# A change to a kernel

A Trainium2 kernel in Tile for eight cores. Each change is traced through the code before it is run; then its result is given, and at the end why.

## The inputs

From the reference program:

~~~python
D_MODEL = 1024
BATCH = 1
SEQ = 2048
DEPTH = 1
ATTN_HEADS = 4
ATTN_HEAD_DIM = 64
ATTN_V_DIM = 2 * ATTN_HEAD_DIM
ATTN_WIDTH = ATTN_HEADS * ATTN_V_DIM
QK_COLS = ATTN_HEADS * 2 * ATTN_HEAD_DIM
Q_BLOCK = 128
CONV_CHANNELS = D_MODEL // 2
CONV_WIDTH = 31
N_BRANCHES = 2
IN_COLS = 2 * QK_COLS + ATTN_WIDTH + 2 * CONV_CHANNELS + N_BRANCHES * D_MODEL
N_GROUPS = 4
EXPERTS_PER_GROUP = 8
N_EXPERTS = N_GROUPS * EXPERTS_PER_GROUP
EXPERT_FF = D_MODEL // 2
TOP_K = 2
MOE_BLOCK = 128
PLE_DIM = 256
EPS = 1e-6
kernel_name = "hybrid_diffattn_conformer_hmoe_block"
~~~

The reference program's inputs, by name, type and shape, before any split over the cores:

~~~text
x: bfloat16 [1, 2048, 1024]
p: bfloat16 [1, 1, 2048, 256]
norm_mix: bfloat16 [1, 1024]
w_in: bfloat16 [1, 1024, 4608]
b_conv_in: bfloat16 [1, 1024]
b_gate: bfloat16 [1, 2048]
q_norm: bfloat16 [1, 2, 64]
k_norm: bfloat16 [1, 2, 64]
lambda_q1: bfloat16 [1, 64]
lambda_k1: bfloat16 [1, 64]
lambda_q2: bfloat16 [1, 64]
lambda_k2: bfloat16 [1, 64]
subln: bfloat16 [1, 128]
w_attn_out: bfloat16 [1, 512, 1024]
conv_w: bfloat16 [1, 31, 512]
conv_b: bfloat16 [1, 512]
conv_ln_g: bfloat16 [1, 512]
conv_ln_b: bfloat16 [1, 512]
w_conv_out: bfloat16 [1, 512, 1024]
b_conv_out: bfloat16 [1, 1024]
w_o: bfloat16 [1, 1024, 1024]
norm_ffn: bfloat16 [1, 1024]
w_router_group: bfloat16 [1, 1024, 4]
b_router_group: bfloat16 [1, 4]
w_router_expert: bfloat16 [1, 1024, 32]
b_router_expert: bfloat16 [1, 32]
w1: bfloat16 [1, 32, 1024, 512]
w3: bfloat16 [1, 32, 1024, 512]
w2: bfloat16 [1, 32, 512, 1024]
norm_ple: bfloat16 [1, 1024]
w_ple_gate: bfloat16 [1, 1024, 1024]
b_ple_gate: bfloat16 [1, 1024]
w_ple_proj: bfloat16 [1, 256, 1024]
~~~

## The kernel

This version passes the check below. Parts that the changes do not touch are left out, as marked.

~~~python
import contextlib
import concourse.bass as bass
import concourse.tile as tile
from concourse import mybir
BF = mybir.dt.bfloat16
F16 = mybir.dt.float16
F32 = mybir.dt.float32
I32 = mybir.dt.int32
ALU = mybir.AluOpType
AF = mybir.ActivationFunctionType
AX = mybir.AxisListType
RG = [list(range(8))]
EPS = 1e-6
BIG = 1.0e30
NBMAX = 11
NBFAST = 5
# ... lines 17 to 20 left out
def kernel(tc, ins, outs):
    nc = tc.nc
    V, S, G, T, SY = nc.vector, nc.scalar, nc.gpsimd, nc.tensor, nc.sync
    st = contextlib.ExitStack()
    def dbg(name, ap):
        if DBG is not None:
            DBG(tc, name, ap)
    def pool(name, bufs=1, side=None):
        return st.enter_context(tc.sbuf_pool(name=name, bufs=bufs, side=side))
    P = pool("persist", side="left")
    small = pool("small", bufs=2, side="left")
    mm_pool = st.enter_context(tc.psum_pool(name="mm", bufs=2))
    def mm(shape, dt=F32, tag="mm"):
        return mm_pool.tile(shape, dt, name=tag, tag=tag)
    x_in = ins["x"]
    w_in = ins["w_in"][0].rearrange("(k p) n -> p k n", p=128)
    pid_sy = SY.partition_id()
# ... lines 38 to 41 left out
    ident_h = P.tile([128, 128], F16, name="ident_h")
    ident_b = P.tile([128, 128], BF, name="ident_b")
    for t_ in (ident_h, ident_b):
        G.memset(t_[:], 0.0)
        G.affine_select(out=t_[:], in_=t_[:], pattern=[[-1, 128]], compare_op=ALU.not_equal, fill=1.0, base=0, channel_multiplier=1)
    mask_q = P.tile([128, 128], BF, name="mask_q")
    G.memset(mask_q[:], 0.0)
    G.affine_select(out=mask_q[:], in_=mask_q[:], pattern=[[-1, 128]], compare_op=ALU.is_ge, fill=-BIG, base=0, channel_multiplier=1)
    mask_k = P.tile([128, 128], BF, name="mask_k")
    G.memset(mask_k[:], 0.0)
    G.affine_select(out=mask_k[:], in_=mask_k[:], pattern=[[1, 128]], compare_op=ALU.is_ge, fill=-BIG, base=0, channel_multiplier=-1)
# ... lines 53 to 58 left out
    G.affine_select(out=tri[:], in_=tri[:], pattern=[[-1, 128]], compare_op=ALU.is_ge, fill=1.0, base=0, channel_multiplier=1)
# ... lines 60 to 74 left out
    V.tensor_scalar(out=hmask[:], in0=iota8[:, bass.ds(pid_v, 1)], scalar1=1.0, scalar2=None, op0=ALU.min)
    def rsqrt(src, n, where=None):
        where = where or small
# ... lines 78 to 80 left out
        V.tensor_scalar(out=ti[:], in0=src.bitcast(I32), scalar1=1, scalar2=None, op0=ALU.arith_shift_right)
        V.tensor_scalar(out=y[:].bitcast(I32), in0=ti[:], scalar1=-1.0, scalar2=float(0x5F3759DF), op0=ALU.mult, op1=ALU.add)
        for _ in range(2):
# ... lines 84 to 88 left out
    def mean_rstd(ss, n, inv):
        v = small.tile([128, n], F32, name="mr", tag=f"mr{n}")
        V.tensor_scalar(out=v[:], in0=ss, scalar1=inv, scalar2=EPS, op0=ALU.mult, op1=ALU.add)
        return rsqrt(v[:], n)
    def col_load(name, src, n):
        t_ = P.tile([128, n], BF, name=name + "_b")
        SY.dma_start(out=t_[:], in_=src)
        f = P.tile([128, n], F32, name=name)
        V.tensor_copy(out=f[:], in_=t_[:])
        return f
    def opened(name, bufs=1, side="right"):
        es = contextlib.ExitStack()
        return es, es.enter_context(tc.sbuf_pool(name=name, bufs=bufs, side=side))
    As, A = opened("a")
    LWs, LW = opened("lw")
    Ks, K_ = opened("kq")
    AWs, AW = opened("aw", bufs=2)
    E2s, E2 = opened("e2")
    E3s, E3 = opened("e3")
    E1s, E1 = opened("e1")
    xo = P.tile([128, 2, 1024], BF, name="xo")
    xh = E2.tile([128, 1024], BF, name="xh")
    SY.dma_start(out=xo[:], in_=x_in[0].rearrange("(b s p) d -> p s b d", b=2, p=128)[:, bass.ds(pid_sy, 1), :, :].rearrange("p s b d -> p (s b) d"))
    g_mix = col_load("g_mix", ins["norm_mix"][0].rearrange("(k p) -> p k", p=128), 8)
    SY.dma_start(out=xh[0:32, :], in_=x_in[0][bass.ds(halo_sy, 32), :])
    SY.dma_start(out=xh[32:64, :], in_=x_in[0][bass.ds(pid_sy * 128 + 992, 32), :])
    wqkv = E1.tile([128, 8, 1536], BF, name="wqkv")
    for j in (2, 0, 1):
        for q in range(2):
            SY.dma_start(out=wqkv[:, 4 * q : 4 * q + 4, 512 * j : 512 * j + 512], in_=w_in[:, 4 * q : 4 * q + 4, 512 * j : 512 * j + 512])
    w_c = LW.tile([128, 8, 1024], BF, name="w_c", tag="wbig")
    for q in range(4):
        SY.dma_start(out=w_c[:, 2 * q : 2 * q + 2, :], in_=w_in[:, 2 * q : 2 * q + 2, 1536:2560])
# ... lines 122 to 124 left out
    for b in range(2):
        G.memset(VV[b][:, :, 128:129], 1.0)
    aG = [A.tile([128, 8, 128], F16, name=f"aG{b}") for b in range(2)]
    wAll = [P.tile([128, 8, 32], F16, name=f"wAll{b}") for b in range(2)]
    tAll = [nc.dram_tensor(f"tAll{b}", [1024, 1024], F16) for b in range(2)]
    recv = [nc.dram_tensor(f"recv{b}", [1024, 1024], BF) for b in range(2)]
    yd = [nc.dram_tensor(f"yd{b}", [1024, 1024], BF) for b in range(2)]
    oAll = [nc.dram_tensor(f"oAll{b}", [1024, 1024], BF) for b in range(2)]
    CCs = contextlib.ExitStack()
    cc = CCs.enter_context(tc.collective(replica_groups=RG, shared_outs=[t_[:] for t_ in QA + KA + VV + aG + wAll] + [t_[:, :] for t_ in tAll + recv + oAll], sems=12))
    sems = list(cc.sems)
    def exchange(dst, src, acq, **pat):
        sm = sems.pop(0)
        inc = cc.remote_dma_broadcast_einops(dst, src, remote_sem=sm, **pat)
        cc.wait_inc(sm, inc, acquire=[acq])
    gqb = P.tile([128, 2, 2, 64], BF, name="gqb")
    SY.dma_start(out=gqb[:, 0], in_=ins["q_norm"][0:1].to_broadcast([128, 2, 64]))
    SY.dma_start(out=gqb[:, 1], in_=ins["k_norm"][0:1].to_broadcast([128, 2, 64]))
    gqk = P.tile([128, 2, 64], F32, name="gqk")
    V.scalar_tensor_tensor(out=gqk[:], in0=gqb[:, 0], scalar=0.125, in1=gqb[:, 1], op0=ALU.mult, op1=ALU.mult)
    uP = E2.tile([128, 2, 8, 128], F16, name="uP")
    uH = E2.tile([128, 8, 64], F16, name="uH")
    xg = E1.tile([128, 2, 2, 8, 128], F16, name="xg")
    rq = P.tile([128, 2], F32, name="rq")
    eq = P.tile([128, 2], F32, name="eq")
    gb8 = g_mix[:].unsqueeze(2)
    for b in (0, 1, 2):
        pp = 64 if b == 2 else 128
        src = xh[0:64, :] if b == 2 else xo[:, b, :]
# ... lines 154 to 160 stand in the diff
        if b < 2:
            u = E1.tile([128, 1024], F16, name="u", tag="u", bufs=2)
            r2 = small.tile([128, 2], F32, name="r2", tag="r2")
            V.tensor_scalar(out=r2[:, 1:2].bitcast(I32), in0=ms[:].bitcast(I32), scalar1=1, scalar2=None, op0=ALU.arith_shift_right)
            V.tensor_scalar(out=r2[:, 0:1].bitcast(I32), in0=r2[:, 1:2].bitcast(I32), scalar1=-1.0, scalar2=float(0x5F3759DF), op0=ALU.mult, op1=ALU.add)
            V.tensor_scalar(out=r2[:, 0:1].bitcast(I32), in0=r2[:, 0:1].bitcast(I32), scalar1=0x7F800000, scalar2=None, op0=ALU.bitwise_and)
            V.tensor_scalar(out=u[:], in0=src, scalar1=r2[:, 0:1], scalar2=None, op0=ALU.mult)
            pt = mm([128, 8, 128], F16)
            for k in range(8):
                T.transpose(pt[:, k, :], in_=u[:, k * 128 : (k + 1) * 128], identity=ident_h[:])
            V.tensor_tensor(out=xg[:, b, 0], in0=pt[:], in1=gb8.to_broadcast([128, 8, 128]), op=ALU.mult)
            x32 = E1.tile([128, 8, 128], F32, name="x32", tag="x32")
            V.tensor_tensor(out=x32[:], in0=pt[:], in1=gb8.to_broadcast([128, 8, 128]), op=ALU.mult)
# ... lines 174 to 181 left out
        u = E1.tile([128, 1024], F16, name="u", tag="u", bufs=2)
        V.tensor_scalar(out=u[0:pp, :], in0=src, scalar1=r[0:pp, :], scalar2=None, op0=ALU.mult)
        pt = mm([128, 8, 128], F16)
        for k in range(8):
            T.transpose(pt[:, k, 0:pp], in_=u[0:pp, k * 128 : (k + 1) * 128], identity=ident_h[0:pp, 0:pp])
        dst = uH if b == 2 else uP[:, b]
        V.tensor_tensor(out=dst[:], in0=pt[:, :, 0:pp], in1=gb8.to_broadcast([128, 8, pp]), op=ALU.mult)
    for b in range(2):
        raw = E1.tile([128, 2, 8, 64], F32, name="raw", tag="raw")
        for c in (2, 0, 1):
            pv = mm([128, 512], tag="s2" if c == 2 else "s1")
            nl = 1 if c == 2 else 2
            for l in range(nl):
                for k in range(8):
                    T.matmul(pv[:], lhsT=xg[:, b, l, k, :], rhs=wqkv[:, k, c * 512 : (c + 1) * 512], start=(l == 0 and k == 0), stop=(l == nl - 1 and k == 7))
            if c < 2:
                S.activation(out=raw[:, c], in_=pv[:].rearrange("p (s d) -> p s d", d=64), func=AF.Copy)
            else:
                vs = E1.tile([128, 4, 2, 128], F16, name="vs", tag="vs")
                for m in range(2):
                    S.activation(out=vs[:, :, m, :], in_=pv[:].rearrange("p (h v) -> p h v", h=4), func=AF.Copy, scale=rq[:, b : b + 1])
        sq = E1.tile([128, 16, 64], F16, name="sq", tag="sq")
        rawf = raw[:].rearrange("p c s d -> p (c s) d")
        S.activation(out=sq[:], in_=rawf, func=AF.Square, scale=0.25)
        ssq = small.tile([128, 16], F32, name="ssq", tag="ssq")
        V.tensor_reduce(out=ssq[:], in_=sq[:], axis=AX.X, op=ALU.add)
        V.tensor_scalar(out=ssq[:], in0=ssq[:], scalar1=0.25, scalar2=eq[:, b : b + 1], op0=ALU.mult, op1=ALU.add)
        rs = rsqrt(ssq[:], 16)
        V.tensor_tensor(out=rawf, in0=rawf, in1=rs[:].unsqueeze(2).to_broadcast([128, 16, 64]), op=ALU.mult)
# ... lines 211 to 213 left out
        V.tensor_tensor(out=rq_, in0=rq_, in1=gqk[:].rearrange("p m d -> p (m d)").unsqueeze(1).to_broadcast([128, 4, 128]), op=ALU.mult)
        V.tensor_copy(out=t1[:, :, 0, :], in_=raw[:, 0])
        S.activation(out=t1[:, :, 1, :], in_=raw[:, 1], func=AF.Copy)
        S.activation(out=t2[:, :, 0, :], in_=raw[:, 1], func=AF.Copy)
        V.tensor_tensor(out=t2[:, :, 1, :], in0=raw[:, 0], in1=t1[:, :, 0, :], op=ALU.subtract)
# ... lines 219 to 222 left out
        for tsrc, f in ((t1, f1), (t2, f2)):
            pt = mm([128, 8, 128], F16, tag="acc")
            for j in range(8):
                T.transpose(pt[:, j, :], in_=tsrc[:, j].rearrange("p m d -> p (m d)"), identity=ident_h[:])
            if f is f1:
                V.tensor_copy(out=f[:], in_=pt[:])
            else:
                S.activation(out=f[:], in_=pt[:], func=AF.Copy)
        sm = sems.pop(0)
        inc = 0
        for dst, src in (
            (QA[b][0:64], f1[0:64]),
            (KA[b][64:128], f1[64:128]),
            (KA[b][0:64], f2[0:64]),
            (QA[b][64:128], f2[64:128]),
            (VV[b][:, :, 0:128], vs[:].rearrange("p h m v -> p (h m) v")),
        ):
            inc += cc.remote_dma_broadcast_einops(dst, src, remote_sem=sm, rearrange="R p S f -> S p R f")
        cc.wait_inc(sm, inc, acquire=[QA[b][:], KA[b][:], VV[b][:]])
# ... lines 242 to 248 stand in the diff
    for j, n in enumerate(("lambda_q1", "lambda_k1", "lambda_q2", "lambda_k2")):
        SY.dma_start(out=lamv[:, j, :], in_=ins[n][0:1, :].to_broadcast([128, 64]))
    lprod = P.tile([128, 2, 64], F32, name="lprod")
    V.tensor_tensor(out=lprod[:], in0=lamv[:, 0::2, :], in1=lamv[:, 1::2, :], op=ALU.mult)
    lsum = P.tile([128, 2], F32, name="lsum")
    V.tensor_reduce(out=lsum[:], in_=lprod[:], axis=AX.X, op=ALU.add)
    S.activation(out=lsum[:], in_=lsum[:], func=AF.Exp)
    nlam = P.tile([128, 1], F32, name="nlam")
    V.tensor_tensor(out=nlam[:], in0=lsum[:, 1:2], in1=lsum[:, 0:1], op=ALU.subtract)
    V.tensor_scalar(out=nlam[:], in0=nlam[:], scalar1=-0.2, scalar2=None, op0=ALU.add)
    m65 = [P.tile([128, 4, 65], F16, name=f"m65_{j}") for j in range(4)]
    for j in range(4):
        G.memset(m65[j][:], 0.0)
    aS = [AW.tile([128, 8, 128], F16, name=f"aS{b}", bufs=1) for b in range(2)]
    def keys(j, n):
        return KA[j // 8][:, j % 8 : j % 8 + n, :]
    def attn_max(b, g):
        mt = m65[2 * b + g]
        mx = AW.tile([128, 4, 4], F32, name="mx", tag="mx")
        for e in range(4):
            i = 4 * g + e
            chunks = [(4 * c, min(4, 8 * b + i + 1 - 4 * c)) for c in range((8 * b + i + 4) // 4)]
            for ch, (j, nb) in enumerate(chunks):
                n = nb * 128
                last = ch == len(chunks) - 1
                ps = mm([128, 512], tag="s1")
                T.matmul(ps[:, 0:n], lhsT=QA[b][:, i, :], rhs=keys(j, nb), start=True, stop=not last)
                if last:
                    T.matmul(ps[:, n - 128 : n], lhsT=ident_b[:], rhs=mask_q[:], start=False, stop=True)
                V.tensor_reduce(out=mx[:, e, ch : ch + 1], in_=ps[:, 0:n], axis=AX.X, op=ALU.max)
            V.tensor_reduce(out=mt[:, e, 64:65], in_=mx[:, e, 0 : len(chunks)], axis=AX.X, op=ALU.max, negate=True)
        pm = mm([128, 4, 128], F16, tag="s1")
        for e in range(4):
            T.transpose(pm[0:65, e, :], in_=mt[:, e, :], identity=ident_h[:])
        V.tensor_copy(out=QA[b][64:65, 4 * g : 4 * g + 4, :], in_=pm[64:65])
    def attn_out(b, g):
        acc = [mm([128, 2, 132], tag="acc") for _ in range(2)]
        for kb in range(8 * b + 4 * g + 4):
# ... lines 287 to 289 left out
            p2 = mm([128, 512], tag="s2")
            T.matmul(p2[:, 0:n], lhsT=keys(kb, 1), rhs=QA[b][:, 4 * g + e0 : 4 * g + 4, :], start=True, stop=not diag)
            if diag:
                T.matmul(p2[:, 0:128], lhsT=ident_b[:], rhs=mask_k[:], start=False, stop=True)
            pT = AW.tile([128, 512], F16, name="pT", tag="pT", bufs=3)
            S.activation(out=pT[:, 0:n], in_=p2[:, 0:n], func=AF.Exp, bias=lns[:])
            for e in range(e0, 4):
                T.matmul(acc[e // 2][:, e % 2, 0:129], lhsT=pT[:, (e - e0) * 128 : (e - e0 + 1) * 128], rhs=VV[kb // 8][:, kb % 8, 0:129], start=(kb == 0 and e % 2 == 0), stop=(kb == 8 * b + 4 * g + e), skip_group_check=True)
        for a in range(2):
            rl = AW.tile([128, 2, 1], F32, name="rl", tag="rl")
            V.reciprocal(out=rl[:], in_=acc[a][:, :, 128:129])
            V.tensor_tensor(out=aS[b][:, 4 * g + 2 * a : 4 * g + 2 * a + 2, :], in0=acc[a][:, :, 0:128], in1=rl[:].to_broadcast([128, 2, 128]), op=ALU.mult)
    def attention(b):
# ... lines 303 to 311 stand in the diff
    SY.dma_start(out=cw[:], in_=ins["conv_w"][0])
    cwT = E2.tile([128, 4, 31], F32, name="cwT")
    for ct in range(4):
        pt = mm([128, 32], BF)
        T.transpose(pt[:, 0:31], in_=cw[:, ct * 128 : (ct + 1) * 128], identity=ident_b[0:31, 0:31])
        V.tensor_copy(out=cwT[:, ct, :], in_=pt[:, 0:31])
    bci = col_load("bci", ins["b_conv_in"][0].rearrange("(k p) -> p k", p=128), 8)
    V.tensor_scalar(out=bci[:, 4:8], in0=bci[:, 4:8], scalar1=0.5, scalar2=None, op0=ALU.mult)
    cvb = col_load("cvb", ins["conv_b"][0].rearrange("(k p) -> p k", p=128), 4)
    clg = col_load("clg", ins["conv_ln_g"][0].rearrange("(k p) -> p k", p=128), 4)
    clb = col_load("clb", ins["conv_ln_b"][0].rearrange("(k p) -> p k", p=128), 4)
    V.tensor_scalar(out=clg[:], in0=clg[:], scalar1=0.5, scalar2=None, op0=ALU.mult)
    V.tensor_scalar(out=clb[:], in0=clb[:], scalar1=0.5, scalar2=None, op0=ALU.mult)
    bco = col_load("bco", ins["b_conv_out"][0].rearrange("(k p) -> p k", p=128), 8)
    bg = col_load("bg", ins["b_gate"][0].rearrange("(k p) -> p k", p=128), 16)
    V.tensor_scalar(out=bg[:], in0=bg[:], scalar1=0.5, scalar2=None, op0=ALU.mult)
    cT = E2.tile([128, 4, 2, 160], F16, name="cT")
    for ct in range(4):
        pa = mm([128, 2, 160])
        pg = mm([128, 2, 160])
        for ps, c0 in ((pg, 512 + ct * 128), (pa, ct * 128)):
            for k in range(8):
                T.matmul(ps[:, :, 32:160], lhsT=w_c[:, k, c0 : c0 + 128], rhs=uP[:, :, k, :], start=(k == 0), stop=(k == 7))
            for k in range(8):
                T.matmul(ps[:, :, 0:32], lhsT=w_c[:, k, c0 : c0 + 128], rhs=uH[:, k, :], start=(k == 0), stop=(k == 7))
        th = E3.tile([128, 2, 160], F32, name="th", tag="th", bufs=2)
        S.activation(out=th[:], in_=pg[:], func=AF.Tanh, scale=0.5, bias=bci[:, 4 + ct : 5 + ct])
# ... lines 339 to 371 stand in the diff
        for j0, nj in ((0, 8), (8, 8), (16, 8), (24, 7)):
            dg = E2.tile([128, 8, 128], BF, name="dg", tag="dg", bufs=5)
            (V if (j0 // 8) % 2 else G).tensor_tensor(
                out=dg[:, 0:nj, :],
                in0=ident_b[:].unsqueeze(1).to_broadcast([128, nj, 128]),
                in1=cwT[:, ct, j0 : j0 + nj].unsqueeze(2).to_broadcast([128, nj, 128]),
                op=ALU.mult,
            )
            for j in range(j0, j0 + nj):
                T.matmul(pc[:], lhsT=dg[:, j - j0, :], rhs=cT[:, ct, :, 2 + j : 130 + j], start=(j == 0), stop=(j == 30))
        S.activation(out=cv[:, 0, ct, :], in_=pc[:], func=AF.Identity, bias=cvb[:, ct : ct + 1])
        V.tensor_tensor(out=cv[:, 1, ct, :], in0=cv[:, 0, ct, :], in1=cv[:, 0, ct, :], op=ALU.mult)
    pst = mm([128, 2, 256])
    for ct in range(4):
        T.matmul(pst[:, 0, :], lhsT=ones_ln[:], rhs=cv[:, 0, ct, :], start=(ct == 0), stop=(ct == 3))
    for ct in range(4):
        T.matmul(pst[:, 1, :], lhsT=ones_ln[:], rhs=cv[:, 1, ct, :], start=(ct == 0), stop=(ct == 3))
    mu = E4.tile([128, 2, 256], F32, name="mu")
    V.tensor_copy(out=mu[:], in_=pst[:])
    var = E4.tile([128, 256], F32, name="var")
    V.tensor_tensor(out=var[:], in0=mu[:, 0, :], in1=mu[:, 0, :], op=ALU.mult)
    V.tensor_tensor(out=var[:], in0=mu[:, 1, :], in1=var[:], op=ALU.subtract)
    V.tensor_scalar(out=var[:], in0=var[:], scalar1=0.0, scalar2=EPS, op0=ALU.max, op1=ALU.add)
    rv_ = rsqrt(var[:], 256, E4)
    xn = E4.tile([128, 4, 256], F32, name="xn")
    V.tensor_tensor(out=xn[:], in0=cv[:, 0], in1=mu[:, 0, :].unsqueeze(1).to_broadcast([128, 4, 256]), op=ALU.subtract)
    V.tensor_tensor(out=xn[:], in0=xn[:], in1=rv_[:].unsqueeze(1).to_broadcast([128, 4, 256]), op=ALU.mult)
    c2 = cv[:, 0]
    for ct in range(4):
        th = E4.tile([128, 256], F32, name="th2", tag="th2", bufs=2)
        V.tensor_scalar(out=xn[:, ct, :], in0=xn[:, ct, :], scalar1=clg[:, ct : ct + 1], scalar2=clb[:, ct : ct + 1], op0=ALU.mult, op1=ALU.add)
# ... lines 403 to 408 stand in the diff
        for k in range(4):
# ... lines 410 to 424 stand in the diff
        SY.dma_start(out=t_[:], in_=src.to_broadcast([128, 1024]))
        return t_
    gffn = bcast_load("gffn", ins["norm_ffn"][0:1, :])
    gple = bcast_load("gple", ins["norm_ple"][0:1, :])
    wr = P.tile([128, 8, 36], BF, name="wr")
    SY.dma_start(out=wr[:, :, 0:4], in_=ins["w_router_group"][0].rearrange("(k p) n -> p k n", p=128))
    SY.dma_start(out=wr[:, :, 4:36], in_=ins["w_router_expert"][0].rearrange("(k p) n -> p k n", p=128))
    br = P.tile([1, 36], BF, name="br")
    SY.dma_start(out=br[:, 0:4], in_=ins["b_router_group"][0:1, :])
# ... lines 434 to 440 stand in the diff
    def row_T(src, dst):
        pt = mm([128, 8, 128], F16)
        for k in range(8):
            T.transpose(pt[:, k, :], in_=src[:, k * 128 : (k + 1) * 128], identity=ident_h[:])
        V.tensor_copy(out=dst, in_=pt[:])
    def rt(shape, name, dt=F32):
        return R_.tile(shape, dt, name=name, tag=name)
    def route_half(bsel):
        bb = slice(bsel, bsel + 1)
        gl = L[:, bb, 0:4]
        el = L[:, bb, 4:36].rearrange("p b (g e) -> p b g e", g=4)
        gmax = rt([128, 1, 1], "gmax")
        V.tensor_reduce(out=gmax[:], in_=gl, axis=AX.X, op=ALU.max)
        gmask = rt([128, 1, 4], "gmask")
        V.tensor_tensor(out=gmask[:], in0=gl, in1=gmax[:].to_broadcast([128, 1, 4]), op=ALU.is_equal)
        gs = rt([128, 1, 4], "gs")
        V.tensor_tensor(out=gs[:], in0=gl, in1=gmax[:].to_broadcast([128, 1, 4]), op=ALU.subtract)
        S.activation(out=gs[:], in_=gs[:], func=AF.Exp)
        gsum = rt([128, 1, 1], "gsum")
        V.tensor_reduce(out=gsum[:], in_=gs[:], axis=AX.X, op=ALU.add)
        V.reciprocal(out=gsum[:], in_=gsum[:])
        em = rt([128, 1, 4, 8], "em")
        V.tensor_tensor(out=em[:], in0=el, in1=gmask[:].unsqueeze(3).to_broadcast([128, 1, 4, 8]), op=ALU.mult)
        e8 = rt([128, 1, 8], "e8")
        V.tensor_reduce(out=e8[:], in_=em[:].rearrange("p b g e -> p b e g"), axis=AX.X, op=ALU.add)
        m1 = rt([128, 1, 1], "m1")
        V.tensor_reduce(out=m1[:], in_=e8[:], axis=AX.X, op=ALU.max)
        k1 = rt([128, 1, 2, 8], "k1")
        V.tensor_tensor(out=k1[:, :, 0, :], in0=e8[:], in1=m1[:].to_broadcast([128, 1, 8]), op=ALU.is_equal)
        e9 = rt([128, 1, 8], "e9")
        V.scalar_tensor_tensor(out=e9[:], in0=k1[:, :, 0, :], scalar=-BIG, in1=e8[:], op0=ALU.mult, op1=ALU.add)
        m2 = rt([128, 1, 1], "m2")
        V.tensor_reduce(out=m2[:], in_=e9[:], axis=AX.X, op=ALU.max)
        V.tensor_tensor(out=k1[:, :, 1, :], in0=e9[:], in1=m2[:].to_broadcast([128, 1, 8]), op=ALU.is_equal)
        wgt = rt([128, 1, 2], "wgt")
        V.tensor_tensor(out=wgt[:, :, 1:2], in0=m2[:], in1=m1[:], op=ALU.subtract)
        S.activation(out=wgt[:, :, 1:2], in_=wgt[:, :, 1:2], func=AF.Exp)
        V.tensor_scalar(out=wgt[:, :, 0:1], in0=wgt[:, :, 1:2], scalar1=1.0, scalar2=None, op0=ALU.add)
        V.reciprocal(out=wgt[:, :, 0:1], in_=wgt[:, :, 0:1])
        V.tensor_tensor(out=wgt[:, :, 0:1], in0=wgt[:, :, 0:1], in1=gsum[:], op=ALU.mult)
        V.tensor_tensor(out=wgt[:, :, 1:2], in0=wgt[:, :, 1:2], in1=wgt[:, :, 0:1], op=ALU.mult)
        w8 = rt([128, 1, 2, 8], "w8")
        V.tensor_tensor(out=w8[:], in0=k1[:], in1=wgt[:].unsqueeze(3).to_broadcast([128, 1, 2, 8]), op=ALU.mult)
        ws = rt([128, 1, 8], "ws")
        V.tensor_tensor(out=ws[:], in0=w8[:, :, 0, :], in1=w8[:, :, 1, :], op=ALU.add)
        for b in range(1):
            V.tensor_tensor(out=w32[:, bsel], in0=ws[:, b, :].unsqueeze(1).to_broadcast([128, 4, 8]), in1=gmask[:, b, :].unsqueeze(2).to_broadcast([128, 4, 8]), op=ALU.mult)
        cidx = rt([128, 1, 2, 8], "cidx")
        for b in range(1):
            V.tensor_tensor(out=cidx[:, b], in0=k1[:, b], in1=iota8[:].unsqueeze(1).to_broadcast([128, 2, 8]), op=ALU.mult)
        cs = rt([128, 1, 2], "cs")
        V.tensor_reduce(out=cs[:], in_=cidx[:], axis=AX.X, op=ALU.add)
        ridf = rt([128, 1, 2], "ridf")
        V.scalar_tensor_tensor(out=ridf[:], in0=cs[:], scalar=128.0, in1=partb[:, 0:1].unsqueeze(2).to_broadcast([128, 1, 2]), op0=ALU.mult, op1=ALU.add)
        V.tensor_copy(out=rid[:, bb], in_=ridf[:])
    h = P.tile([128, 2, 1024], F32, name="h")
    L = P.tile([128, 2, 36], F32, name="L")
    w32 = P.tile([128, 2, 4, 8], F16, name="w32")
# ... lines 499 to 520 stand in the diff
            for d in range(4):
                for k in range(4):
                    T.matmul(pa[:, d, :], lhsT=w_ao[:, k, (4 * q + d) * 128 : (4 * q + d + 1) * 128], rhs=aT[:, k, :], start=(k == 0), stop=(k == 3))
            ma = RW.tile([128, 4, 128], F32, name="ma", tag="ma")
            V.tensor_tensor(out=ma[:], in0=pa[:], in1=gta[:, 4 * q : 4 * q + 4, bs], op=ALU.mult)
            V.tensor_tensor(out=mT[:, 4 * q : 4 * q + 4, :], in0=ma[:], in1=mb[:, 4 * q : 4 * q + 4, bs], op=ALU.add)
        for n in range(2):
            ph = mm([128, 512])
            for k in range(8):
                T.matmul(ph[:], lhsT=mT[:, k, :], rhs=w_o[:, k, n * 512 : (n + 1) * 512], start=(k == 0), stop=(k == 7))
            V.scalar_tensor_tensor(out=h[:, b, n * 512 : (n + 1) * 512], in0=ph[:], scalar=0.5, in1=xo[:, b, n * 512 : (n + 1) * 512], op0=ALU.mult, op1=ALU.add)
        tt = RW.tile([128, 1024], F16, name="tt", tag="tt")
        norm_row(h[:, b, :], gffn, tt[:])
        exchange(tAll[b][:, :].rearrange("(r p) d -> p r d", r=8), tt[:], tAll[b][:, :], repeat="R p d -> S p R d")
        tT = RW.tile([128, 8, 128], F16, name="tT", tag="tT")
        row_T(tt, tT[:])
        pl = mm([128, 36])
        for k in range(8):
            T.matmul(pl[:], lhsT=tT[:, k, :], rhs=wr[:, k, :], start=(k == 0), stop=False)
        T.matmul(pl[:], lhsT=onesrow[:], rhs=br[:], start=False, stop=True)
# ... lines 541 to 558 stand in the diff
        wsel = wsel_[:]
        hit = rt([128, 4, 8], "hit", F16)
        V.tensor_scalar(out=hit[:], in0=wsel.rearrange("p t g -> p g t"), scalar1=0.0, scalar2=None, op0=ALU.is_gt)
        pw = mm([128, 2, 32])
        T.matmul(pw[:, 0, :], lhsT=tri[:], rhs=hit[:].rearrange("p g t -> p (g t)"), start=True, stop=True)
        T.matmul(pw[:, 1, :], lhsT=ones_f[:], rhs=hit[:].rearrange("p g t -> p (g t)"), start=True, stop=True)
        tot = rt([128, 32], "tot")
        V.tensor_copy(out=tot[:], in_=pw[:, 1, :])
# ... lines 567 to 569 left out
        V.tensor_tensor_scan(out=cum[:], data0=zer[:], data1=tot[:], initial=0.0, op0=ALU.mult, op1=ALU.add)
        pos = rt([128, 4, 8], "pos")
        posf = pos[:].rearrange("p g t -> p (g t)")
        V.tensor_tensor(out=posf, in0=cum[:], in1=tot[:], op=ALU.subtract)
        V.tensor_tensor(out=posf, in0=posf, in1=pw[:, 0, :], op=ALU.add)
# ... lines 575 to 577 left out
        V.tensor_copy(out=cbeg[:, 1:4], in_=cend[:, 0:3])
        cnt = rt([128, 4], "cnt")
        V.tensor_tensor(out=cnt[:], in0=cend, in1=cbeg[:], op=ALU.subtract)
        cnti = rt([128, 4], "cnti", I32)
        V.tensor_scalar(out=cnti[:], in0=cnt[:], scalar1=127.0, scalar2=None, op0=ALU.add)
        V.tensor_scalar(out=cnti[:], in0=cnti[:], scalar1=7, scalar2=None, op0=ALU.arith_shift_right)
        nblk = rt([128, 4], "nblk")
        V.tensor_copy(out=nblk[:], in_=cnti[:])
        eblk = rt([128, 4], "eblk")
        V.tensor_tensor_scan(out=eblk[:], data0=zer[:, 0:4], data1=nblk[:], initial=0.0, op0=ALU.mult, op1=ALU.add)
        off = rt([128, 4], "off")
        V.tensor_tensor(out=off[:], in0=eblk[:], in1=nblk[:], op=ALU.subtract)
        V.scalar_tensor_tensor(out=off[:], in0=off[:], scalar=128.0, in1=cbeg[:], op0=ALU.mult, op1=ALU.subtract)
        V.tensor_tensor(out=pos[:], in0=pos[:], in1=off[:].unsqueeze(2).to_broadcast([128, 4, 8]), op=ALU.add)
        V.scalar_tensor_tensor(out=pos[:], in0=pos[:], scalar=1.0, in1=hit[:], op0=ALU.add, op1=ALU.mult)
        p16 = rt([128, 8], "p16")
        V.tensor_reduce(out=p16[:], in_=pos[:].rearrange("p g t -> p t g"), axis=AX.X, op=ALU.add)
        pi = rt([128, 2, 8], "pi", I32)
        V.tensor_scalar(out=pi[:, 0, :], in0=p16[:], scalar1=-1.0, scalar2=None, op0=ALU.add)
        V.tensor_scalar(out=pi[:, 1, :], in0=pi[:, 0, :], scalar1=7, scalar2=None, op0=ALU.arith_shift_right)
        V.tensor_scalar(out=pi[:, 0, :], in0=pi[:, 0, :], scalar1=127, scalar2=None, op0=ALU.bitwise_and)
        lo = rt([128, 8], "lo", F16)
        V.tensor_copy(out=lo[:], in_=pi[:, 0, :])
        hi = rt([128, 8], "hi")
        V.tensor_copy(out=hi[:], in_=pi[:, 1, :])
        oh = rt([128, 8, 128], "oh", F16)
        V.tensor_tensor(out=oh[:], in0=iota128[:].unsqueeze(1).to_broadcast([128, 8, 128]), in1=lo[:].unsqueeze(2).to_broadcast([128, 8, 128]), op=ALU.is_equal)
        wv = rt([128, 8], "wv")
        V.tensor_reduce(out=wv[:], in_=wsel, axis=AX.X, op=ALU.add)
        ohh = rt([128, 8, NBMAX], "ohh")
        V.tensor_tensor(out=ohh[:], in0=iota_nb[:].unsqueeze(1).to_broadcast([128, 8, NBMAX]), in1=hi[:].unsqueeze(2).to_broadcast([128, 8, NBMAX]), op=ALU.is_equal)
        vals = rt([128, 8, 2, NBMAX], "vals", F16)
        V.tensor_tensor(out=vals[:, :, 0, :], in0=ohh[:], in1=tokid[:].unsqueeze(2).to_broadcast([128, 8, NBMAX]), op=ALU.mult)
        V.tensor_tensor(out=vals[:, :, 1, :], in0=ohh[:], in1=wv[:].unsqueeze(2).to_broadcast([128, 8, NBMAX]), op=ALU.mult)
        pidx = mm([128, 2, NBMAX])
        for t_ in range(8):
            T.matmul(pidx[:], lhsT=oh[:, t_, :], rhs=vals[:, t_, :, :], start=(t_ == 0), stop=(t_ == 7))
        wsl = P.tile([128, NBMAX], F32, name=f"wsl{b}")
        V.tensor_copy(out=wsl[:], in_=pidx[:, 1, :])
        gidx = P.tile([128, NBMAX], I32, name=f"gidx{b}")
        V.tensor_copy(out=gidx[:], in_=pidx[:, 0, :])
        sidf = rt([128, NBMAX], "sidf")
        V.tensor_scalar(out=sidf[:], in0=wsl[:], scalar1=0.0, scalar2=8192.0, op0=ALU.is_equal, op1=ALU.mult)
        V.tensor_tensor(out=sidf[:], in0=sidf[:], in1=pidx[:, 0, :], op=ALU.add)
        sidx = P.tile([128, NBMAX], I32, name=f"sidx{b}")
        V.tensor_copy(out=sidx[:], in_=sidf[:])
        eg = rt([128, 3, NBMAX], "eg")
        V.tensor_tensor(out=eg[:], in0=iota_nb[:].unsqueeze(1).to_broadcast([128, 3, NBMAX]), in1=eblk[:, 0:3].unsqueeze(2).to_broadcast([128, 3, NBMAX]), op=ALU.is_ge)
        egs = rt([128, NBMAX], "egs")
        V.tensor_reduce(out=egs[:], in_=eg[:].rearrange("p g n -> p n g"), axis=AX.X, op=ALU.add)
        ctl = P.tile([128, NBMAX + 1], I32, name=f"ctl{b}")
# ... lines 629 to 637 stand in the diff
        for k in range(8):
            T.transpose(pt[:, k, :], in_=xs[:, k * 128 : (k + 1) * 128], identity=ident_h[:])
        V.tensor_copy(out=xT[:], in_=pt[:])
        pa = mm([128, 512], tag="s1")
        for k in range(8):
            T.matmul(pa[:], lhsT=xT[:, k, :], rhs=W1[:, bass.ds(ev * 8 + k, 1), :], start=(k == 0), stop=(k == 7))
        pb = mm([128, 512], tag="s1")
        for k in range(8):
            T.matmul(pb[:], lhsT=xT[:, k, :], rhs=W3[:, bass.ds(ev * 8 + k, 1), :], start=(k == 0), stop=(k == 7))
        sa = MP.tile([128, 512], F16, name="sa", tag="sa")
        S.activation(out=sa[:], in_=pa[:], func=AF.Silu)
        hd = MP.tile([128, 512], F16, name="hd", tag="hd")
        V.tensor_tensor(out=hd[:], in0=pb[:], in1=sa[:], op=ALU.mult)
        ph = mm([128, 4, 128], F16, tag="acc")
        for k in range(4):
            T.transpose(ph[:, k, :], in_=hd[:, k * 128 : (k + 1) * 128], identity=ident_h[:])
        hT = MP.tile([128, 4, 128], F16, name="hT", tag="hT")
        V.tensor_copy(out=hT[:], in_=ph[:])
        ys = MP.tile([128, 1024], BF, name="ys", tag="ys")
        for n in range(2):
            py = mm([128, 512], tag="s2")
            for k in range(4):
# ... lines 660 to 672 stand in the diff
        for c in range(2):
            G.indirect_dma_start(out=yg[:, c, :], out_offset=None, in_=recv[b][:, :], in_offset=bass.IndirectOffsetOnAxis(ap=rid[:, b, c : c + 1], axis=0))
        for c in range(2):
            V.tensor_tensor(out=h[:, b, :], in0=h[:, b, :], in1=yg[:, c, :], op=ALU.add)
        hn = PL2.tile([128, 1024], F16, name="hn", tag="hn")
        norm_row(h[:, b, :], gple, hn[:])
        hnT = PL2.tile([128, 8, 128], F16, name="hnT", tag="hnT")
        row_T(hn, hnT[:])
        ob = PL2.tile([128, 1024], BF, name="ob", tag="ob")
        for n in range(2):
            ns = slice(n * 512, (n + 1) * 512)
            pz = mm([128, 512])
            T.matmul(pz[:], lhsT=onesrow[:], rhs=bpg[:, ns], start=True, stop=False)
            for k in range(8):
                T.matmul(pz[:], lhsT=hnT[:, k, :], rhs=wpg[:, k, ns], start=False, stop=(k == 7))
            gz = PL2.tile([128, 512], F32, name="gz", tag="gz")
            S.activation(out=gz[:], in_=pz[:], func=AF.Tanh, scale=0.5)
            V.tensor_scalar(out=gz[:], in0=gz[:], scalar1=0.5, scalar2=0.5, op0=ALU.mult, op1=ALU.add)
            V.tensor_tensor(out=gz[:], in0=gz[:], in1=pp[:, b, ns], op=ALU.mult)
            V.tensor_tensor(out=ob[:, ns], in0=gz[:], in1=h[:, b, ns], op=ALU.add)
# ... lines 693 to 728 stand in the diff
    PL2s.close()
    PL1s.close()
    MPs.close()
    LWs.close()
    As.close()
    Rs.close()
    MW2s.close()
    MWs.close()
    st.close()
~~~

## The check

Each version is built for the chip and then run in the instruction-level simulator with its race detector on. The run must end, and the outputs must be finite and agree with the reference within bounds. A version can fail by a data race, a semaphore race, a deadlock, NaN or inf, wrong values, a read of memory that it has not written, or a refusal by the build. The simulator fills memory that was never written with NaN and refuses most reads of bytes that still belong to an earlier tile. Tile gives a tile its slot at its first write; tiles of one tag take their slots in the order in which the code first writes them, while other ready work may be reordered; a deadlock over slots is found when the kernel is built.

## Change 1, to the kernel above

~~~diff
--- before.py
+++ after.py
@@ -154,7 +154,7 @@
         ss = small.tile([128, 1], F32, name="ss", tag="ss")
         if b == 2:
             V.memset(ss[:], 1.0)
-        junk = small.tile([128, 1024], F16, name="junk", tag="junk")
+        junk = small.tile([128, 1024], F16, name="junk", tag="junk", bufs=1)
         S.activation(out=junk[0:pp, :], in_=src, func=AF.Square, accum_out=ss[0:pp, :])
         ms = small.tile([128, 1], F32, name="ms", tag="ms")
         V.tensor_scalar(out=ms[:], in0=ss[:], scalar1=1.0 / 1024, scalar2=EPS, op0=ALU.mult, op1=ALU.add)
@@ -242,7 +242,6 @@
     E1s.close()
     MWs, MW = opened("mw", side="left")
     W1 = MW.tile([128, 32, 512], BF, name="W1")
-    W3 = MW.tile([128, 32, 512], BF, name="W3")
     subg = col_load("subg", ins["subln"][0].rearrange("(d o) -> d o", o=1), 1)
     V.tensor_scalar(out=subg[:], in0=subg[:], scalar1=0.8, scalar2=None, op0=ALU.mult)
     lamv = P.tile([128, 4, 64], BF, name="lamv")
@@ -303,9 +302,28 @@
         attn_out(b, 0)
         attn_out(b, 1)
         exchange(aG[b][:], aS[b][:], aG[b][:], rearrange="R p S f -> S p R f")
+    aTs = {}
+    def row_pre(b):
+        aGv = aG[b][:].rearrange("p (h m) v -> p h m v", m=2)
+        ad = AW.tile([128, 4, 128], F32, name="ad", tag="ad", bufs=1)
+        V.scalar_tensor_tensor(out=ad[:], in0=aGv[:, :, 1, :], scalar=nlam[:], in1=aGv[:, :, 0, :], op0=ALU.mult, op1=ALU.add)
+        asq = AW.tile([128, 4, 128], F32, name="asq", tag="asq", bufs=1)
+        S.activation(out=asq[:], in_=ad[:], func=AF.Square)
+        s4 = AW.tile([128, 4], F32, name="s4", tag="s4")
+        V.tensor_reduce(out=s4[:], in_=asq[:], axis=AX.X, op=ALU.add)
+        r4 = mean_rstd(s4[:], 4, 1.0 / 128)
+        ah = AW.tile([128, 4, 128], F16, name="ah", tag="ah", bufs=1)
+        V.tensor_tensor(out=ah[:], in0=ad[:], in1=r4[:].unsqueeze(2).to_broadcast([128, 4, 128]), op=ALU.mult)
+        pt = mm([128, 4, 128], F16, tag="acc")
+        for k in range(4):
+            T.transpose(pt[:, k, :], in_=ah[:, k, :], identity=ident_h[:])
+        aT = A.tile([128, 4, 128], F16, name=f"aT{b}")
+        V.tensor_scalar(out=aT[:], in0=pt[:], scalar1=subg[:], scalar2=None, op0=ALU.mult)
+        aTs[b] = aT
     attn_max(0, 0)
     attn_max(0, 1)
     attention(0)
+    row_pre(0)
     attn_max(1, 0)
     attn_max(1, 1)
     cw = E2.tile([31, 512], BF, name="cw")
@@ -339,33 +357,7 @@
         V.tensor_scalar(out=th[:], in0=th[:], scalar1=0.5, scalar2=0.5, op0=ALU.mult, op1=ALU.add)
         V.scalar_tensor_tensor(out=cT[:, ct], in0=pa[:], scalar=bci[:, ct : ct + 1], in1=th[:], op0=ALU.add, op1=ALU.mult)
     V.tensor_scalar(out=cT[:, :, 0, 0:32], in0=cT[:, :, 0, 0:32], scalar1=hmask[:], scalar2=None, op0=ALU.mult)
-    w_co = E2.tile([128, 4, 1024], BF, name="w_co")
-    gta = A.tile([128, 8, 256], F16, name="gta")
-    gtb = E2.tile([128, 8, 256], F16, name="gtb")
-    for gc in range(8):
-        wg = E3.tile([128, 8, 256], BF, name="wg", tag="wg", bufs=4)
-        SY.dma_start(out=wg[:], in_=w_in[:, :, 2560 + gc * 256 : 2816 + gc * 256])
-        for j in range(2):
-            pg = mm([128, 256])
-            for k in range(8):
-                T.matmul(pg[:], lhsT=wg[:, k, j * 128 : (j + 1) * 128], rhs=uP[:, :, k, :], start=(k == 0), stop=(k == 7))
-            i = gc * 2 + j
-            S.activation(out=(gta if i < 8 else gtb)[:, i % 8, :], in_=pg[:], func=AF.Tanh, scale=0.5, bias=bg[:, i : i + 1])
-    SY.dma_start(out=w_co[:], in_=ins["w_conv_out"][0].rearrange("(k p) n -> p k n", p=128))
-    for g_ in (gta, gtb):
-        V.tensor_scalar(out=g_[:], in0=g_[:], scalar1=1.0, scalar2=None, op0=ALU.add)
-    E3s.close()
     E4s, E4 = opened("e4")
-    w_ao = LW.tile([128, 4, 1024], BF, name="w_ao", tag="wmid")
-    w_o = LW.tile([128, 8, 1024], BF, name="w_o", tag="wbig")
-    SY.dma_start(out=w_ao[:], in_=ins["w_attn_out"][0].rearrange("(k p) n -> p k n", p=128))
-    SY.dma_start(out=w_o[:], in_=ins["w_o"][0].rearrange("(k p) n -> p k n", p=128))
-    def expert_load(dst, name, n):
-        for e in range(4):
-            pid_e = SY.snap(pid_sy + 8 * e)
-            SY.dma_start(out=dst[:, e * n : e * n + n, :], in_=ins[name][0].rearrange("e (k p) n -> p e k n", p=128)[:, bass.ds(pid_e, 1)].rearrange("p e k n -> p (e k) n"))
-    expert_load(W1, "w1", 8)
-    expert_load(W3, "w3", 8)
     cv = E4.tile([128, 2, 4, 256], F16, name="cv")
     for ct in range(4):
         pc = mm([128, 256])
@@ -403,6 +395,35 @@
         S.activation(out=th[:], in_=xn[:, ct, :], func=AF.Tanh)
         V.scalar_tensor_tensor(out=c2[:, ct, :], in0=th[:], scalar=1.0, in1=xn[:, ct, :], op0=ALU.add, op1=ALU.mult)
     dbg("c2", c2)
+    w_co = E2.tile([128, 4, 1024], BF, name="w_co")
+    gta = A.tile([128, 8, 256], F16, name="gta")
+    gtb = E2.tile([128, 8, 256], F16, name="gtb")
+    for gc in range(8):
+        wg = E3.tile([128, 8, 256], BF, name="wg", tag="wg", bufs=4)
+        SY.dma_start(out=wg[:], in_=w_in[:, :, 2560 + gc * 256 : 2816 + gc * 256])
+        for j in range(2):
+            pg = mm([128, 256])
+            for k in range(8):
+                T.matmul(pg[:], lhsT=wg[:, k, j * 128 : (j + 1) * 128], rhs=uP[:, :, k, :], start=(k == 0), stop=(k == 7))
+            i = gc * 2 + j
+            S.activation(out=(gta if i < 8 else gtb)[:, i % 8, :], in_=pg[:], func=AF.Tanh, scale=0.5, bias=bg[:, i : i + 1])
+    SY.dma_start(out=w_co[:], in_=ins["w_conv_out"][0].rearrange("(k p) n -> p k n", p=128))
+    for g_ in (gta, gtb):
+        V.tensor_scalar(out=g_[:], in0=g_[:], scalar1=1.0, scalar2=None, op0=ALU.add)
+    w_ao = LW.tile([128, 4, 1024], BF, name="w_ao", tag="wmid")
+    w_o = LW.tile([128, 8, 1024], BF, name="w_o", tag="wbig")
+    SY.dma_start(out=w_ao[:], in_=ins["w_attn_out"][0].rearrange("(k p) n -> p k n", p=128))
+    SY.dma_start(out=w_o[:], in_=ins["w_o"][0].rearrange("(k p) n -> p k n", p=128))
+    def expert_load(dst, name, n):
+        for e in range(4):
+            pid_e = SY.snap(pid_sy + 8 * e)
+            SY.dma_start(out=dst[:, e * n : e * n + n, :], in_=ins[name][0].rearrange("e (k p) n -> p e k n", p=128)[:, bass.ds(pid_e, 1)].rearrange("p e k n -> p (e k) n"))
+    expert_load(W1, "w1", 8)
+    zt = E2.tile([128, 1024], BF, name="zt")
+    V.memset(zt[:], 0.0)
+    for b in range(2):
+        for z in range(8):
+            SY.dma_start(out=yd[b][z * 128 : (z + 1) * 128, :], in_=zt[:])
     mb = A.tile([128, 8, 256], F16, name="mb")
     for d in range(8):
         pb = mm([128, 256])
@@ -410,15 +431,13 @@
             T.matmul(pb[:], lhsT=w_co[:, k, d * 128 : (d + 1) * 128], rhs=c2[:, k, :], start=(k == 0), stop=(k == 3))
         V.scalar_tensor_tensor(out=mb[:, d, :], in0=pb[:], scalar=bco[:, d : d + 1], in1=gtb[:, d, :], op0=ALU.add, op1=ALU.mult)
     E4s.close()
+    E3s.close()
     E2s.close()
     MW2s, MW2 = opened("mw2", side="left")
+    W3 = MW2.tile([128, 32, 512], BF, name="W3")
     W2 = MW2.tile([128, 16, 1024], BF, name="W2")
+    expert_load(W3, "w3", 8)
     expert_load(W2, "w2", 4)
-    zt = P.tile([128, 1024], BF, name="zt")
-    V.memset(zt[:], 0.0)
-    for b in range(2):
-        for z in range(8):
-            SY.dma_start(out=yd[b][z * 128 : (z + 1) * 128, :], in_=zt[:])
     Rs, R_ = opened("route", side="left")
     def bcast_load(name, src):
         t_ = P.tile([128, 1024], BF, name=name)
@@ -434,7 +453,7 @@
     SY.dma_start(out=br[:, 4:36], in_=ins["b_router_expert"][0:1, :])
     def norm_row(src, gain, dst):
         ss = small.tile([128, 1], F32, name="ss2", tag="ss")
-        junk = small.tile([128, 1024], F16, name="junk2", tag="junk")
+        junk = small.tile([128, 1024], F16, name="junk2", tag="junk", bufs=1)
         S.activation(out=junk[:], in_=src, func=AF.Square, accum_out=ss[:])
         r = mean_rstd(ss[:], 1, 1.0 / 1024)
         V.scalar_tensor_tensor(out=dst, in0=src, scalar=r[:], in1=gain[:], op0=ALU.mult, op1=ALU.mult)
@@ -499,22 +518,7 @@
     rid = P.tile([128, 2, 2], I32, name="rid")
     def row_stage(b, RW):
         bs = slice(b * 128, (b + 1) * 128)
-        aGv = aG[b][:].rearrange("p (h m) v -> p h m v", m=2)
-        ad = RW.tile([128, 4, 128], F32, name="ad", tag="ad")
-        V.scalar_tensor_tensor(out=ad[:], in0=aGv[:, :, 1, :], scalar=nlam[:], in1=aGv[:, :, 0, :], op0=ALU.mult, op1=ALU.add)
-        asq = RW.tile([128, 4, 128], F32, name="asq", tag="asq")
-        S.activation(out=asq[:], in_=ad[:], func=AF.Square)
-        s4 = RW.tile([128, 4], F32, name="s4", tag="s4")
-        V.tensor_reduce(out=s4[:], in_=asq[:], axis=AX.X, op=ALU.add)
-        r4 = mean_rstd(s4[:], 4, 1.0 / 128)
-        ah = RW.tile([128, 4, 128], F16, name="ah", tag="ah")
-        V.tensor_tensor(out=ah[:], in0=ad[:], in1=r4[:].unsqueeze(2).to_broadcast([128, 4, 128]), op=ALU.mult)
-        pt = mm([128, 4, 128], F16)
-        for k in range(4):
-            T.transpose(pt[:, k, :], in_=ah[:, k, :], identity=ident_h[:])
-        aT = RW.tile([128, 4, 128], F16, name="aT", tag="aT")
-        V.tensor_scalar(out=aT[:], in0=pt[:], scalar1=subg[:], scalar2=None, op0=ALU.mult)
-        dbg(f"aT{b}", aT[:])
+        aT = aTs[b]
         mT = RW.tile([128, 8, 128], F16, name="mT", tag="mT")
         for q in range(2):
             pa = mm([128, 4, 128])
@@ -541,18 +545,6 @@
         V.tensor_copy(out=L[:, b, :], in_=pl[:])
         route_half(b)
         exchange(wAll[b][:], w32[:, b].rearrange("p g e -> p (g e)"), wAll[b][:], repeat="R p f -> S p R f")
-    RW0s, RW0 = opened("rw0")
-    row_stage(0, RW0)
-    RW0s.close()
-    attention(1)
-    AWs.close()
-    Ks.close()
-    MPs, MP = opened("mp", bufs=2)
-    RW1s, RW1 = opened("rw1")
-    row_stage(1, RW1)
-    RW1s.close()
-    dbg("h", h[:])
-    dbg("L", L[:])
     def index(b):
         wsel_ = rt([128, 8, 4], "wsel")
         V.tensor_copy(out=wsel_[:], in_=wAll[b][:].rearrange("p r (g e) -> p (r g) e", e=8)[:, :, bass.ds(pid_v, 1)].rearrange("p (r g) o -> p r (g o)", g=4))
@@ -629,9 +621,26 @@
         V.tensor_copy(out=ctl[:, 0:NBMAX], in_=egs[:])
         V.tensor_copy(out=ctl[:, NBMAX : NBMAX + 1], in_=eblk[:, 3:4])
         return gidx, wsl, sidx, ctl
-    def block(b, j, gidx, wsl, sidx, ctl):
-        xs = MP.tile([128, 1024], F16, name="xs", tag="xs")
-        G.indirect_dma_start(out=xs[:], out_offset=None, in_=tAll[b][:, :], in_offset=bass.IndirectOffsetOnAxis(ap=gidx[:, j : j + 1], axis=0))
+    RW0s, RW0 = opened("rw0")
+    row_stage(0, RW0)
+    RW0s.close()
+    ix0 = index(0)
+    attention(1)
+    row_pre(1)
+    AWs.close()
+    Ks.close()
+    MPs, MP = opened("mp", bufs=2)
+    RW1s, RW1 = opened("rw1")
+    row_stage(1, RW1)
+    RW1s.close()
+    dbg("h", h[:])
+    dbg("L", L[:])
+    def gather(b, j, ix):
+        xs = MP.tile([128, 1024], F16, name="xs", tag="xs", bufs=3)
+        G.indirect_dma_start(out=xs[:], out_offset=None, in_=tAll[b][:, :], in_offset=bass.IndirectOffsetOnAxis(ap=ix[0][:, j : j + 1], axis=0))
+        return xs
+    def block(b, j, xs, ix):
+        _, wsl, sidx, ctl = ix
         ev = T.value_load(ctl[0:1, j : j + 1], min_val=0, max_val=3)
         xT = MP.tile([128, 8, 128], F16, name="xT", tag="xT")
         pt = mm([128, 8, 128], F16, tag="acc")
@@ -660,13 +669,10 @@
                 T.matmul(py[:], lhsT=hT[:, k, :], rhs=W2[:, bass.ds(ev * 4 + k, 1), n * 512 : (n + 1) * 512], start=(k == 0), stop=(k == 3))
             S.activation(out=ys[:, n * 512 : (n + 1) * 512], in_=py[:], func=AF.Copy, scale=wsl[:, j : j + 1])
         G.indirect_dma_start(out=yd[b][:, :], out_offset=bass.IndirectOffsetOnAxis(ap=sidx[:, j : j + 1], axis=0), in_=ys[:], in_offset=None, bounds_check=1023, oob_is_err=False)
-    def experts(b, ix):
-        nbt = nc.values_load(ix[3][0:1, NBMAX : NBMAX + 1], min_val=0, max_val=NBMAX)
-        for j in range(NBFAST):
-            block(b, j, *ix)
+    def overflow(b, ix, nbt):
         with tc.If(nbt > NBFAST):
             for j in range(NBFAST, NBMAX):
-                block(b, j, *ix)
+                block(b, j, gather(b, j, ix), ix)
         exchange(recv[b][:, :].rearrange("(R a) d -> R a d", R=8), yd[b][:, :].rearrange("(S a) d -> S a d", S=8), recv[b][:, :], rearrange="R S a d -> S R a d")
     def ple(b, PL2):
         yg = PL2.tile([128, 2, 1024], BF, name="yg", tag="yg")
@@ -693,36 +699,47 @@
         exchange(oAll[b][:, :].rearrange("(r p) d -> p r d", r=8), ob[:], oAll[b][:, :], repeat="R p d -> S p R d")
         for q in range(4):
             (SY if q % 2 == 0 else S).dma_start(out=outs[0][0][b * 1024 + q * 256 : b * 1024 + q * 256 + 256, :], in_=oAll[b][q * 256 : q * 256 + 256, :])
-    ix0 = index(0)
     ix1 = index(1)
-    experts(0, ix0)
-    wpg = LW.tile([128, 8, 1024], BF, name="wpg", tag="wbig")
-    V.tensor_copy(out=wpg[:, 0, 0:1], in_=wAll[1][:, 0, 0:1])
-    SY.dma_start(out=wpg[:], in_=ins["w_ple_gate"][0].rearrange("(k p) n -> p k n", p=128))
-    wpp = LW.tile([128, 4, 1024], BF, name="wpp", tag="wmid")
-    V.tensor_copy(out=wpp[:, 0, 0:1], in_=wAll[1][:, 0, 0:1])
-    SY.dma_start(out=wpp[:, 0:2, :], in_=ins["w_ple_proj"][0].rearrange("(k p) n -> p k n", p=128))
-    PL1s, PL1 = opened("ple1")
-    bpg = PL1.tile([1, 1024], BF, name="bpg")
-    SY.dma_start(out=bpg[:], in_=ins["b_ple_gate"][0:1, :])
-    pown = PL1.tile([128, 2, 256], BF, name="pown")
-    SY.dma_start(out=pown[:], in_=ins["p"][0, 0].rearrange("(b s p) d -> p s b d", b=2, p=128)[:, bass.ds(pid_sy, 1)].rearrange("p s b d -> p (s b) d"))
-    pT_ = PL1.tile([128, 2, 256], BF, name="pT_")
-    for k in range(2):
-        pt = mm([128, 256], BF)
-        for b in range(2):
-            T.transpose(pt[:, b * 128 : (b + 1) * 128], in_=pown[:, b, k * 128 : (k + 1) * 128], identity=ident_b[:])
-        V.tensor_copy(out=pT_[:, k, :], in_=pt[:])
-    pp = PL1.tile([128, 2, 1024], BF, name="pp")
-    for b in range(2):
-        for n in range(2):
-            pq = mm([128, 512])
+    ixs = (ix0, ix1)
+    todo = [(b, j) for b in range(2) for j in range(NBFAST)]
+    nbts = [nc.values_load(ix[3][0:1, NBMAX : NBMAX + 1], min_val=0, max_val=NBMAX) for ix in ixs]
+    ready = {}
+    PL2s = None
+    for n, (b, j) in enumerate(todo):
+        for f in todo[n : n + 3]:
+            if f not in ready:
+                ready[f] = gather(*f, ixs[f[0]])
+        block(b, j, ready[(b, j)], ixs[b])
+        if (b, j) == (1, 0):
+            overflow(0, ix0, nbts[0])
+            wpg = LW.tile([128, 8, 1024], BF, name="wpg", tag="wbig")
+            V.tensor_copy(out=wpg[:, 0, 0:1], in_=wAll[1][:, 0, 0:1])
+            SY.dma_start(out=wpg[:], in_=ins["w_ple_gate"][0].rearrange("(k p) n -> p k n", p=128))
+            wpp = LW.tile([128, 4, 1024], BF, name="wpp", tag="wmid")
+            V.tensor_copy(out=wpp[:, 0, 0:1], in_=wAll[1][:, 0, 0:1])
+            SY.dma_start(out=wpp[:, 0:2, :], in_=ins["w_ple_proj"][0].rearrange("(k p) n -> p k n", p=128))
+            PL1s, PL1 = opened("ple1")
+            bpg = PL1.tile([1, 1024], BF, name="bpg")
+            SY.dma_start(out=bpg[:], in_=ins["b_ple_gate"][0:1, :])
+            pown = PL1.tile([128, 2, 256], BF, name="pown")
+            SY.dma_start(out=pown[:], in_=ins["p"][0, 0].rearrange("(b s p) d -> p s b d", b=2, p=128)[:, bass.ds(pid_sy, 1)].rearrange("p s b d -> p (s b) d"))
+            pT_ = PL1.tile([128, 2, 256], BF, name="pT_")
             for k in range(2):
-                T.matmul(pq[:], lhsT=pT_[:, k, b * 128 : (b + 1) * 128], rhs=wpp[:, k, n * 512 : (n + 1) * 512], start=(k == 0), stop=(k == 1))
-            S.activation(out=pp[:, b, n * 512 : (n + 1) * 512], in_=pq[:], func=AF.Copy)
-    experts(1, ix1)
-    PL2s, PL2 = opened("ple2")
-    ple(0, PL2)
+                pt = mm([128, 256], BF)
+                for b in range(2):
+                    T.transpose(pt[:, b * 128 : (b + 1) * 128], in_=pown[:, b, k * 128 : (k + 1) * 128], identity=ident_b[:])
+                V.tensor_copy(out=pT_[:, k, :], in_=pt[:])
+            pp = PL1.tile([128, 2, 1024], BF, name="pp")
+            for b in range(2):
+                for n in range(2):
+                    pq = mm([128, 512])
+                    for k in range(2):
+                        T.matmul(pq[:], lhsT=pT_[:, k, b * 128 : (b + 1) * 128], rhs=wpp[:, k, n * 512 : (n + 1) * 512], start=(k == 0), stop=(k == 1))
+                    S.activation(out=pp[:, b, n * 512 : (n + 1) * 512], in_=pq[:], func=AF.Copy)
+            PL2s, PL2 = opened("ple2")
+        if (b, j) == (1, 3):
+            ple(0, PL2)
+    overflow(1, ix1, nbts[1])
     ple(1, PL2)
     CCs.close()
     dbg("h2", h[:])
~~~

### Trace

1. The diff, in order.
 - `junk` and `junk2` in `small` get `bufs=1`.
 - `W3` leaves pool `mw` and becomes a tile of `mw2`, loaded after `MW2` opens.
 - `row_pre(b)` takes the subtraction, norm and transpose out of `row_stage`. Its scratch is in `AW`, its PSUM tag is "acc", and its result is `aT{b}` in `A`.
 - The gate loop, `w_co`, `w_ao`, `w_o` and the load of `W1` move after the conv layer norm. `E3` stays open below `E4`.
 - `zt` moves from `P` to `E2`, and the zeroing of `yd` moves earlier.
 - `index(0)` moves before `attention(1)`.
 - `gather` is split from `block`, with `xs` at 3 buffers and prefetch of two. `overflow(0)` follows block (1,0), and `ple(0)` follows block (1,3).

2. Does the stack of pools still close in order? The right side opens a, lw, kq, aw, e2, e3, e1. `E1s.close()` comes first, then e4 opens above e3. The closes are `E4s`, `E3s`, `E2s`, then rw0 opens and closes, then `AWs`, `Ks`; then mp and rw1 open and rw1 closes; then ple1 and ple2 open. The tail closes PL2s, PL1s, MPs, LWs, As. On the left it closes Rs, MW2s, MWs. Every close takes the top pool.

3. Space.
 - During e4, against the old e3 phase (which had W3): W3 takes 32*512*2 = 32768 bytes away and junk 2048. The printed E4 tiles are cv 4096, mu 2048, var 1024, xn 4096 and th2 2048, 13312 in all, plus rsqrt scratch at 1024 bytes a tile. Growth is about 20 KiB plus scratch, below 34 KiB removed. `zt` moves 2048 from P to E2 and cancels.
 - In rw0: AW +5120 and a few bytes for the second s4, A +2048, rw0 loses ad, asq, ah, aT (6144) and s4; P −2048, junk −2048. W3 changes pool only. This is a decrease.
 - In mp + ple1 + ple2: A +2048, the third `xs` +2048, P −2048, junk −2048. The sum is zero, so the old fit carries over.

4. `row_pre(0)`: who writes what it reads? `nlam` and `subg` are written before its definition. `aG[0]` is acquired by the `exchange` at the end of `attention(0)`. `ad`, `asq`, `ah` are fully written at [128,4,128] before use. `pt` in "acc" has its four 128-column transposes of F16, 1024 bytes, one bank. The two `acc` tiles of `attn_out(0,1)` are read by `V.reciprocal` and the multiply before it, so a slot comes free. `aT` reads PSUM through one VectorE tensor input with a pointer scalar in SBUF, which the Trainium skill allows. `row_pre(1)` runs before `AWs.close()`, and rewrites `ad` in its single buffer after the first trip's reads. `aT0` and `aT1` have separate names in A, so both survive until `row_stage`. Closed.

5. Moved conv and gates. `c2 = cv[:, 0]` lives in E4, which stays open through the `mb` loop; `w_co` is loaded before it. `gtb` gets its +1 before the loop reads it. `uP` in E2 is still live for the gate matmuls. `wg` in E3 cycles four slots over eight trips, each slot's reader issued before its reuse. `w_o` takes w_c's "wbig" slot, and the last reader of `w_c` is the `pa`/`pg` loop, earlier. `W1` and `W3` are filled by `expert_load` before any block; `expert_load` is defined before its three calls. `MW2.tile` for W3 follows the opening of `MW2`.

6. `yd` zeroing: `zt` is memset, then 16 DMAs read it. `E2s.close()` comes after, and reuse of the bytes waits on the tile's release. The scatter into `yd[b]` comes much later in code and is ordered as a write after a write on the same DRAM tensor.

7. `index(0)` before `attention(1)`: it reads `wAll[0]`, acquired in `row_stage(0)`. Its results are P tiles named with b; its scratch is R_, open until the end. `route_half(1)` then uses R_ tags between the two index calls; the printed tags of `route_half` and `index` do not overlap, and results carried over (gidx, wsl, sidx, ctl) are not in R_. Lines 567 to 569 and 575 to 577 are left out and unchanged.

8. The expert loop by hand. todo has 10 entries.
 - n=0: gathers 0, 1, 2 fill three slots; block 0 reads the first.
 - n=1: gather 3 needs a slot; block 0's transposes are already in the code, so it comes free.
 - n=5, entry (1,0): gather 7 takes the slot of 4; live are 5, 6, 7. Block 5 frees one.
 - n=9: no new gather; block (1,4) runs.
 Each block has `ixs[b]` with its own gidx, wsl, sidx and ctl.

9. Does `overflow(0)` deadlock over `xs`? At that point entries 6 and 7 hold two slots until blocks after the `If`. Overflow gather j=5 takes the slot freed by block 5. Gather j=6 would need entry 6's slot under strict rotation, and that reader lies after the `If`: a cycle. The slots, however, are taken at first write from a pool of free slots, and j=5's slot is released by its block's transposes before j=6's gather in code. So j=5 to j=10 use one slot serially. After the `If`, gather 8 takes that slot again. This closes under free-slot allocation, with some residue.

10. Shadowed names. Inside branch (1,0) the loops `for b in range(2)` and `for n in range(2)` rebind b and n. Both end at 1, j remains 0, so the following test `(b, j) == (1, 3)` sees (1, 0) and is false, as intended. The next trip rebinds n, b, j. At (1,3), `ple(0, PL2)` runs with PL2, `pp`, `wpg` and `bpg` set two trips earlier.

11. Exchanges: QKV 2, aG 2, tAll and wAll 4, recv 2, oAll 2: 12 pops for `sems=12`, in the same order on every core, each with its own semaphore. New order recv0, oAll0, recv1, oAll1. `recv[0]` is acquired in `overflow(0)` before `ple(0)` gathers from it. All scatters of batch 0, overflow ones included, precede the exchange reading `yd[0]`. `wpg` takes w_o's slot after `row_stage(1)`'s matmuls.

12. Junk with one buffer: every write is followed only by its own activation, with no later reader, so nothing can wait in a cycle. Both printed users give the same `bufs=1`.

13. Weighing: no certain fault was found. The riskiest access is the overflow gather of `xs` with two prefetched tiles live; it is covered by the free slot that each overflow block gives back. Register pressure from the two held `nbts` values is small. The forecast is a pass.

Verdict before the run: it passes the check (chance of passing: 77 in 100).

### Result

The version deadlocked.

~~~text
concourse.bass_interp.DeadlockException: Deadlock detected!
Tile xs_2811 (needed by I-2810, BassTileConditionalBlock from kernel.py::673) is waiting for a slot of tag 'xs' (without tag= or offset=, a tile's tag is its name) of pool 'mp' (bufs=3); only 2 of that tag's slots are held (by xs_2672, xs_2741), but this control-flow block can't start until as many are free as its body uses.
If the tiles on a line above must be live at the same time, raise bufs= for their tag or give some of them another tag.
Core 0, ins I-3225, InstRemoteDMABroadcastHostgenTriggerAnt from kernel.py::138 deadlocked waiting for instruction I-3224, InstDMACopy from kernel.py::671 to complete in instruction I-3225
Core 0, ins I-3225, InstRemoteDMABroadcastHostgenTriggerAnt from kernel.py::138 deadlocked waiting for instruction I-3155, InstDMACopy from kernel.py::671 to complete in instruction I-3225
Core 0, ins I-3226, InstRemoteWaitInc from kernel.py::139 deadlocked waiting for instruction I-3225, InstRemoteDMABroadcastHostgenTriggerAnt from kernel.py::138 to complete in instruction I-3226
Core 0, ins I-3272, InstDMACopy from kernel.py::640 deadlocked waiting for instruction I-3159, InstDMACopy from kernel.py::640 to start in instruction I-3272
Core 0, ins I-3284, InstMatmult from kernel.py::648 deadlocked waiting for instruction I-3203, InstMatmult from kernels/tile_own_6557bac
~~~

## Trying a fix

The first line of the message says that the conditional block I-2810, whose body first writes `xs_2811`, cannot start: `xs_2672` and `xs_2741` hold two of the three `xs` slots. That block is `tc.If(nbt > NBFAST)` in `overflow(0)`. Its body gathers six `xs` tiles, so it wants all three slots at its start, not one slot reused serially as step 9 assumed. The window `todo[n : n + 3]` gathered (1,1) at n=4 and (1,2) at n=5, before block (1,0) and the `If`; their only readers, blocks (1,1) and (1,2), follow it. The other lines wait behind this, and the last is cut. Stopping the window there costs no bytes, unlike a separate tag. `overflow(1)` follows the last block and holds none.

~~~diff
--- before.py
+++ after.py
@@ -707,5 +707,5 @@
     PL2s = None
     for n, (b, j) in enumerate(todo):
-        for f in todo[n : n + 3]:
+        for f in todo[n : n + 3 if n > NBFAST else min(n + 3, NBFAST + 1)]:
             if f not in ready:
                 ready[f] = gather(*f, ixs[f[0]])
~~~

For n=0 to 5 the window now ends at entry 5, so all six gathered tiles are read by blocks before the `If`, and its body can take three slots. At n=6 entries 6, 7 and 8 are gathered afresh, and never more than three are live. No space is added. The risk left is a second fault that the deadlock hid, such as the two held `nbts` values or a race around the moved `yd` zeroing; neither looks likely. Chance of passing: 85 in 100.

The patched version passed the check.

The run confirms that holding no `xs` tile across the `If` ends the deadlock; the patched version was not run on a chip. The patch cures the fault. It gives up the prefetch of (1,1) and (1,2) ahead of the `If`. A separate tag for the overflow gathers is another place, at a cost in space. "For n=0 to 5 the window now ends at entry 5" is false: at n=0 it ends at entry 2.

## Why change 1 failed

A Tile `If` is scheduled as a discrete unit, and by the message's rule it starts only when as many slots of a tag are free as its whole body uses.

The kernel before the change allocated `xs` inside `block`, so no gathered tile was held across the `If`.

On a chip. The build stops while the instructions are being ordered, so no program exists and nothing reaches a chip.

The trace in hindsight. Step 9 asked the right question, then closed it wrongly: "So j=5 to j=10 use one slot serially." It assumed that an `If` can start with one slot free and reuse it serially, as straight code may. It also admitted "some residue", yet step 13 called the place covered.

The printed code was enough for the count of held tiles: the window `todo[n : n + 3]`, `bufs=3`, and the place of `overflow(0, ix0, nbts[0])` ahead of both later readers. The patched version changes that window alone, and it passes.

Step 12 is loosely worded: `junk` is the output of its activation and nothing reads it afterwards. Its conclusion stands. Step 10 miscounts: entry (1,3) is three trips after (1,0), at n = 8 against n = 5, not two; nothing turns on it.

To carry over. When any tile is held across a `tc.If` whose body allocates the same tag, count the slots held at entry by tiles still read after it, and compare the rest with what the whole body needs (at most `bufs`), since the block starts only when that many are free.
